# PEER pre-pass: three more spilled blocks, expert-block matmuls issued in quarters between gate-scatter steps, and block 0's routing tail moved past the scatter loop

A Trainium2 kernel in Tile, reviewed for correctness before it was run.

## The reference

~~~python
import math
import jax, jax.numpy as jnp
from jax import lax
import numpy as np
D_MODEL = 1024
BATCH = 1
SEQ = 512
DEPTH = 1
PLE_DIM = 256
D_MIX = D_MODEL
D_SSM = D_MIX // 2
SSM_GROUP = 16
N_SSM_GROUPS = D_SSM // SSM_GROUP
SSM_STATE = 64
D_SGU = D_MIX - D_SSM
SGU_CHUNK = 128
N_SGU_HEADS = 4
SGU_HEAD_DIM = D_SGU // N_SGU_HEADS
D_IN = D_SSM + 2 * D_SGU
PEER_HEADS = 8
PEER_NKEYS = 128
PEER_NEXPERTS = PEER_NKEYS * PEER_NKEYS
PEER_TOPK = 16
PEER_HALF = 128
PEER_QDIM = 2 * PEER_HALF
PEER_BLOCK = 128
EPS = 1e-6
kernel_name = "hymba_s5_sgu_peer_block"
def _gelu(x):
    return jax.nn.gelu(x, approximate=False)
def _rmsnorm(x, g):
    x32 = x.astype(jnp.float32)
    y = x32 * lax.rsqrt(jnp.mean(x32 * x32, axis=-1, keepdims=True) + EPS)
    return (y * g.astype(jnp.float32)).astype(x.dtype)
def _s5(xs, a_re, a_im, log_dt, b_re, b_im, c_re, c_im, d):
    bsz, s, _ = xs.shape
    f32 = jnp.float32
    u = xs.astype(f32).reshape(bsz, s, N_SSM_GROUPS, SSM_GROUP)
    lam_re, lam_im = a_re.astype(f32), a_im.astype(f32)
    dt = jnp.exp(log_dt.astype(f32))[:, None]
    mag = jnp.exp(lam_re * dt)
    ang = lam_im * dt
    abar_re, abar_im = mag * jnp.cos(ang), mag * jnp.sin(ang)
    nr, ni = abar_re - 1.0, abar_im
    den = lam_re * lam_re + lam_im * lam_im
    coef_re = (nr * lam_re + ni * lam_im) / den
    coef_im = (ni * lam_re - nr * lam_im) / den
    br, bi = b_re.astype(f32), b_im.astype(f32)
    bbar_re = coef_re[..., None] * br - coef_im[..., None] * bi
    bbar_im = coef_re[..., None] * bi + coef_im[..., None] * br
    bu_re = jnp.einsum('bsgc,gpc->sbgp', u, bbar_re)
    bu_im = jnp.einsum('bsgc,gpc->sbgp', u, bbar_im)
    a_s_re = jnp.broadcast_to(abar_re[None, None], (s, 1, N_SSM_GROUPS, SSM_STATE))
    a_s_im = jnp.broadcast_to(abar_im[None, None], (s, 1, N_SSM_GROUPS, SSM_STATE))
    def combine(e1, e2):
        a1r, a1i, b1r, b1i = e1
        a2r, a2i, b2r, b2i = e2
        ar = a1r * a2r - a1i * a2i
        ai = a1r * a2i + a1i * a2r
        bo_r = a2r * b1r - a2i * b1i + b2r
        bo_i = a2r * b1i + a2i * b1r + b2i
        return ar, ai, bo_r, bo_i
    _, _, h_re, h_im = lax.associative_scan(combine, (a_s_re, a_s_im, bu_re, bu_im), axis=0)
    y = (jnp.einsum('sbgp,gcp->bsgc', h_re, c_re.astype(f32))
         - jnp.einsum('sbgp,gcp->bsgc', h_im, c_im.astype(f32)))
    y = y + d.astype(f32).reshape(N_SSM_GROUPS, SSM_GROUP) * u
    return y.reshape(bsz, s, D_SSM).astype(xs.dtype)
def _sgu(u, v, ln_g, ln_b, ws, bs):
    bsz, s, _ = u.shape
    nc = s // SGU_CHUNK
    u = _gelu(u)
    v = _gelu(v)
    v32 = v.astype(jnp.float32).reshape(bsz, s, N_SGU_HEADS, SGU_HEAD_DIM)
    mu = jnp.mean(v32, axis=-1, keepdims=True)
    var = jnp.mean(jnp.square(v32 - mu), axis=-1, keepdims=True)
    vn = ((v32 - mu) * lax.rsqrt(var + EPS)
          * ln_g.astype(jnp.float32).reshape(N_SGU_HEADS, SGU_HEAD_DIM)
          + ln_b.astype(jnp.float32).reshape(N_SGU_HEADS, SGU_HEAD_DIM)).astype(u.dtype)
    vc = vn.reshape(bsz, nc, SGU_CHUNK, N_SGU_HEADS, SGU_HEAD_DIM)
    causal = jnp.tril(jnp.ones((SGU_CHUNK, SGU_CHUNK), dtype=bool))
    wsm = jnp.where(causal[None], ws, jnp.zeros_like(ws))
    mixed = jnp.einsum('hts,bcshd->bcthd', wsm, vc) + bs.T[None, None, :, :, None]
    return u * mixed.reshape(bsz, s, D_SGU).astype(u.dtype)
def _peer(xn, wq, keys, u_tab, v_tab):
    bsz, s, d = xn.shape
    t = bsz * s
    xt = xn.reshape(t, d)
    q = (xt @ wq).reshape(t, PEER_HEADS, 2, PEER_HALF)
    sc = jnp.einsum('thkd,hknd->thkn', q, keys).astype(jnp.float32)
    s1, i1 = lax.top_k(sc[:, :, 0], PEER_TOPK)
    s2, i2 = lax.top_k(sc[:, :, 1], PEER_TOPK)
    cand = (s1[..., :, None] + s2[..., None, :]).reshape(t, PEER_HEADS, PEER_TOPK * PEER_TOPK)
    top_s, ci = lax.top_k(cand, PEER_TOPK)
    ia, ib = ci // PEER_TOPK, ci % PEER_TOPK
    experts = (jnp.take_along_axis(i1, ia, axis=-1) * PEER_NKEYS
               + jnp.take_along_axis(i2, ib, axis=-1))
    gates = jax.nn.softmax(top_s, axis=-1).astype(xn.dtype)
    nb = t // PEER_BLOCK
    def block(args):
        xb, eb, gb = args
        ub = u_tab[eb]
        act = _gelu(jnp.einsum('td,thkd->thk', xb, ub)) * gb
        vb = v_tab[eb]
        return jnp.einsum('thk,thkd->td', act, vb)
    y = lax.map(block, (xt.reshape(nb, PEER_BLOCK, d),
                        experts.reshape(nb, PEER_BLOCK, PEER_HEADS, PEER_TOPK),
                        gates.reshape(nb, PEER_BLOCK, PEER_HEADS, PEER_TOPK)))
    return y.reshape(bsz, s, d)
def setup_inputs(seed: int = 0) -> dict:
    key = jax.random.key(seed)
    ks = jax.random.split(key, 32)
    n = jax.random.normal
    L, D = DEPTH, D_MODEL
    G, P, C = N_SSM_GROUPS, SSM_STATE, SSM_GROUP
    a_im = jnp.broadcast_to(jnp.pi * jnp.arange(P, dtype=jnp.float32), (L, G, P))
    return {
        "x": n(ks[0], (BATCH, SEQ, D), jnp.float32),
        "p": n(ks[1], (DEPTH, BATCH, SEQ, PLE_DIM), jnp.float32),
        "ln_mix_g": 1.0 + 0.02 * n(ks[2], (L, D), jnp.float32),
        "w_in": n(ks[3], (L, D, D_IN), jnp.float32) * D ** -0.5,
        "s5_a_re": -0.5 + 0.01 * n(ks[4], (L, G, P), jnp.float32),
        "s5_a_im": a_im + 0.01 * n(ks[5], (L, G, P), jnp.float32),
        "s5_log_dt": jax.random.uniform(ks[6], (L, G), jnp.float32, math.log(1e-3), math.log(1e-1)),
        "s5_b_re": n(ks[7], (L, G, P, C), jnp.float32) * (2 * C) ** -0.5,
        "s5_b_im": n(ks[8], (L, G, P, C), jnp.float32) * (2 * C) ** -0.5,
        "s5_c_re": n(ks[9], (L, G, C, P), jnp.float32) * (2 * P) ** -0.5,
        "s5_c_im": n(ks[10], (L, G, C, P), jnp.float32) * (2 * P) ** -0.5,
        "s5_d": n(ks[11], (L, D_SSM), jnp.float32),
        "glu_w": n(ks[12], (L, D_SSM, D_SSM), jnp.float32) * D_SSM ** -0.5,
        "glu_b": 0.02 * n(ks[13], (L, D_SSM), jnp.float32),
        "sgu_ln_g": 1.0 + 0.02 * n(ks[14], (L, D_SGU), jnp.float32),
        "sgu_ln_b": 0.02 * n(ks[15], (L, D_SGU), jnp.float32),
        "sgu_ws": n(ks[16], (L, N_SGU_HEADS, SGU_CHUNK, SGU_CHUNK), jnp.float32) * SGU_CHUNK ** -0.5,
        "sgu_b": 1.0 + 0.02 * n(ks[17], (L, N_SGU_HEADS, SGU_CHUNK), jnp.float32),
        "out_norm_ssm": 1.0 + 0.02 * n(ks[18], (L, D_SSM), jnp.float32),
        "out_norm_sgu": 1.0 + 0.02 * n(ks[19], (L, D_SGU), jnp.float32),
        "w_out": n(ks[20], (L, D_MIX, D), jnp.float32) * D_MIX ** -0.5,
        "ln_ffn_g": 1.0 + 0.02 * n(ks[21], (L, D), jnp.float32),
        "peer_wq": n(ks[22], (L, D, PEER_HEADS * PEER_QDIM), jnp.float32) * D ** -0.5,
        "peer_keys": n(ks[23], (L, PEER_HEADS, 2, PEER_NKEYS, PEER_HALF), jnp.float32) * PEER_HALF ** -0.5,
        "peer_u": n(ks[24], (L, PEER_NEXPERTS, D), jnp.float32) * D ** -0.5,
        "peer_v": n(ks[25], (L, PEER_NEXPERTS, D), jnp.float32) * PEER_HEADS ** -0.5,
        "ple_norm_g": 1.0 + 0.02 * n(ks[26], (L, D), jnp.float32),
        "ple_w_gate": n(ks[27], (L, D, D), jnp.float32) * D ** -0.5,
        "ple_w_proj": n(ks[28], (L, PLE_DIM, D), jnp.float32) * PLE_DIM ** -0.5,
        "final_g": 1.0 + 0.02 * n(ks[29], (D,), jnp.float32),
    }
def reference(x, p, ln_mix_g, w_in, s5_a_re, s5_a_im, s5_log_dt, s5_b_re, s5_b_im,
              s5_c_re, s5_c_im, s5_d, glu_w, glu_b, sgu_ln_g, sgu_ln_b, sgu_ws, sgu_b,
              out_norm_ssm, out_norm_sgu, w_out, ln_ffn_g, peer_wq, peer_keys, peer_u,
              peer_v, ple_norm_g, ple_w_gate, ple_w_proj, final_g):
    h = x
    for i in range(DEPTH):
        xn = _rmsnorm(h, ln_mix_g[i])
        z = xn @ w_in[i]
        xs = z[..., :D_SSM]
        u = z[..., D_SSM:D_SSM + D_SGU]
        v = z[..., D_SSM + D_SGU:]
        ys = _s5(xs, s5_a_re[i], s5_a_im[i], s5_log_dt[i], s5_b_re[i], s5_b_im[i],
                 s5_c_re[i], s5_c_im[i], s5_d[i])
        ys = _gelu(ys)
        ys = ys * jax.nn.sigmoid(ys @ glu_w[i] + glu_b[i])
        yg = _sgu(u, v, sgu_ln_g[i], sgu_ln_b[i], sgu_ws[i], sgu_b[i])
        mix = jnp.concatenate([_rmsnorm(ys, out_norm_ssm[i]),
                               _rmsnorm(yg, out_norm_sgu[i])], axis=-1)
        h = h + mix @ w_out[i]
        hn = _rmsnorm(h, ln_ffn_g[i])
        h = h + _peer(hn, peer_wq[i], peer_keys[i], peer_u[i], peer_v[i])
        gate = jax.nn.sigmoid(_rmsnorm(h, ple_norm_g[i]) @ ple_w_gate[i])
        h = h + gate * (p[i] @ ple_w_proj[i])
    return _rmsnorm(h, final_g)
_first_inputs = setup_inputs
def setup_inputs(seed=0):
    import zlib
    import numpy as np
    out = dict(_first_inputs(seed))
    spreads = {}
    factors = {}
    for name, (base, spread) in spreads.items():
        noise = np.random.default_rng([zlib.crc32(name.encode()), seed]).standard_normal(out[name].shape)
        drawn = base * np.exp(spread * noise) if base else spread * noise
        out[name] = __import__('jax').numpy.asarray(drawn.astype(out[name].dtype))
    for name, factor in factors.items():
        out[name] = (out[name] * factor).astype(out[name].dtype)
    return out
_narrow_inputs = setup_inputs
def setup_inputs(seed=0):
    out = dict(_narrow_inputs(seed))
    wider = {'s5_a_re': 12.0,
     'glu_b': 6.8,
     'sgu_ln_g': 5.98,
     'sgu_ln_b': 6.24,
     'sgu_b': 5.02,
     'out_norm_ssm': 4.05,
     'out_norm_sgu': 4.09,
     'ln_ffn_g': 3.33,
     'ple_norm_g': 12.0,
     'final_g': 3.3}
    for name, times in wider.items():
        mean = out[name].mean()
        out[name] = (mean + times * (out[name] - mean)).astype(out[name].dtype)
    return out
_drawn_inputs = setup_inputs
def setup_inputs(seed=0):
    import zlib
    import numpy as np
    out = dict(_drawn_inputs(seed))
    spreads = {}
    factors = {}
    for name, (base, spread) in spreads.items():
        noise = np.random.default_rng([zlib.crc32(name.encode()), seed]).standard_normal(out[name].shape)
        drawn = base * np.exp(spread * noise) if base else spread * noise
        out[name] = __import__('jax').numpy.asarray(drawn.astype(out[name].dtype))
    for name, factor in factors.items():
        out[name] = (out[name] * factor).astype(out[name].dtype)
    return out
~~~

## The kernel before

This version passed the check below.

Parts that the change does not touch are left out, as marked.

~~~python
import math
from contextlib import ExitStack, nullcontext
import concourse.bass as bass
import concourse.tile as tile
from concourse import mybir
from concourse.masks import make_identity
from concourse._compat import with_exitstack
F32 = mybir.dt.float32
F32R = mybir.dt.float32r
BF16 = mybir.dt.bfloat16
I32 = mybir.dt.int32
U32 = mybir.dt.uint32
AF = mybir.ActivationFunctionType
ALU = mybir.AluOpType
AX = mybir.AxisListType
PSUM = bass.MemoryType.PSUM
P = 128
D = 1024
T = 512
NT = T // P
ND = D // P
DS = 512
NF = DS // P
NPAIR = 16
L = 4
NJ = T // L
H = 8
K = 16
NK = 128
EPS = 1e-6
NEG = -3.0e38
MAGIC = 12582912.0
NS = 128
TD = T - NS
TC = 32
NDC = TD // TC
RG = 4
AHEAD = 40
NAHEAD = AHEAD + 2
HB = 4
NSC = 12
WB = 6
W8 = 4
BACK = "VVVV"
SCE = "VVVV"
WARM = 0
XNA = (0, 1, 2, 3)
U4S = "VVVV"
PR = {"bc": -100, "glu": 100, "pj": -250, "po": -20, "q": -200, "r": -400, "rhos": -150, "s0": 50, "tab": 150, "uw": -100, "wglu": 100, "wog": 300, "wos": 150, "x": -20}
RENG = "VVVV"
UEV = "AAAA"
LNE = "VVVV"
TG = 8
OB = 2
GBEG = 3
GEND = 8
WGE = "VVVVV"
TR = 2
W7 = "V"
SPC = 6
LASTP = slice(512, 768), slice(768, D)
SEND = 6
VPRE = 16
PRE0 = 18
PRE = 33
SPILL = 21
GPIECE = 256
FLEAD = 24
PREX = 2
PREY = 1
FAR = [AHEAD + 4 + i * (NK - 24 - AHEAD) // SPILL for i in range(SPILL)]
NPRE = AHEAD + SPILL
PREM = PRE + PREX + PREY
UORD = []
for _i in range(AHEAD):
    UORD.append(_i)
    if _i % 2 == 0 or _i < AHEAD - 4 and len(UORD) - _i - 1 < SPILL - (AHEAD - 4 - _i) // 2:
        if len(UORD) - _i - 1 < SPILL:
            UORD.append(FAR[len(UORD) - _i - 1])
UORD += [_b for _b in range(NK) if _b not in UORD]
assert sorted(UORD) == list(range(NK)) and set(UORD[:NPRE]) == set(range(AHEAD)) | set(FAR)
COLS = {}
_o = 0
# ... lines 84 to 87 left out
NCOL = _o
ROWS = {"ln_g": (0, 512), "ln_b": (512, 512), "ffn": (1024, 1024), "fin": (2048, 1024)}
NROW = 3072
NCAND = 16 + 7 * 8 + 8
@with_exitstack
def tile_hybrid_block(ctx: ExitStack, tc: tile.TileContext, x, p_t, cols_d, rows_d, w_in, s5_b, s5_c, glu_w, ws_t,
                      w_out, wq, keys_t, uv, ut, ple_wg, ple_wp, out):
    nc = tc.nc
    V, S, G, PE = nc.vector, nc.scalar, nc.gpsimd, nc.tensor
    base = ctx.enter_context(tc.tile_pool(name="base", bufs=1))
    ident = base.tile([P, P], F32, name="ident")
    make_identity(nc, ident)
    cols = base.tile([P, NCOL], F32, name="cols")
    nc.sync.dma_start(cols, cols_d)
    mhalf = base.tile([P, 16], F32, name="mhalf")
    G.memset(mhalf, -0.5)
    ones = base.tile([P, 2], F32, name="ones")
    G.memset(ones, 1.0)
    def col(name, j=0, n=1):
        o, _ = COLS[name]
        return cols[:, o + j:o + j + n]
    def row_tile(pool, name, t=None):
        o, n = ROWS[name]
        if t is None:
            t = pool.tile([P, n], F32, name="row_" + name)
        nc.sync.dma_start(t, bass.AP(tensor=rows_d.tensor, offset=rows_d.offset + o, ap=[[0, P], [1, n]]))
        return t
    def prio(name):
        return tc.high_priority(PR[name]) if PR.get(name) else nullcontext()
    small = ctx.enter_context(tc.tile_pool(name="small", bufs=4))
    ctx.enter_context(tc.manual_schedule())
    psums = ExitStack()
    psa, psb = (psums.enter_context(tc.tile_pool(name=n, bufs=4, space=PSUM)) for n in ("psa", "psb"))
    ps = psb
    def pst(name, pool=None):
        return (pool or ps).tile([P, 512], F32, name=name, tag="ps")
    def rstd_of(ss, n, inv):
        r = small.tile([P, n], F32, name="rstd", tag=f"rstd{n}")
        G.tensor_scalar(r, ss, inv, EPS, op0=ALU.mult, op1=ALU.add)
        G.tensor_tensor(r, r, mhalf[:, :n], op=ALU.pow)
        return r
    def mm3(o, lhs, rhs, start, stop):
        (lh, ll), (rh, rl) = lhs, rhs
# ... lines 131 to 133 left out
    def split_sb(hi, lo, src, eng=None, piece=GPIECE):
        S.copy(hi, src)
        if eng is not G:
            V.tensor_tensor(lo, src, hi.bitcast(F32), op=ALU.subtract)
            return
        h, l, s = (a if len(a.shape) == 2 else a.rearrange("p a b -> p (a b)") for a in (hi.bitcast(F32), lo, src))
        for o in range(0, l.shape[1], piece):
            sl = slice(o, o + piece)
# ... lines 142 to 145 left out
    def w_load(src, nk, n):
        w = stage.tile([P, nk, n], F32, name="wstage", tag="wstage")
        nc.sync.dma_start(w, src.rearrange("(a p) n -> p a n", p=P))
        return w
    def w_split(w, pool, name, eng, tag=None, bufs=1):
        nk, n = w.shape[1], w.shape[2]
        hi = pool.tile([P, nk, n], F32R, name=name + "h", tag=(tag or name) + "h", bufs=bufs)
        lo = pool.tile([P, nk, n], F32R, name=name + "l", tag=(tag or name) + "l", bufs=bufs)
        split_sb(hi, lo, w, eng)
        return [(hi[:, a, :], lo[:, a, :]) for a in range(nk)]
    def cmul(e, o_re, o_im, ar, ai, br, bi, t1):
        e.tensor_tensor(t1, ai, bi, op=ALU.mult)
# ... lines 158 to 162 left out
    dpool = ctx.enter_context(tc.tile_pool(name="dram", bufs=1, space=bass.MemoryType.DRAM))
    hs_ = ExitStack()
    hsb = hs_.enter_context(tc.tile_pool(name="hsb", bufs=1, side="right")).tile([P, NT, D], F32, name="hsb")
    front = ExitStack()
    fp = front.enter_context(tc.tile_pool(name="front", bufs=1))
    stage = front.enter_context(tc.tile_pool(name="stage", bufs=WB))
    s5 = ExitStack()
    sp = s5.enter_context(tc.tile_pool(name="s5", bufs=1, side="right"))
    fw = s5.enter_context(tc.tile_pool(name="fw", bufs=2, side="right"))
    win = ExitStack()
    wp = win.enter_context(tc.tile_pool(name="win", bufs=1))
    ysT = [fp.tile([P, T], F32, name=f"ysT{f}") for f in range(NF)]
    gu_ = fp.tile([P, NT, 512], F32, name="gu")
    gu = [gu_[:, i, :] for i in range(NT)]
    gv = [fp.tile([P, 512], F32, name=f"gv{i}") for i in range(NT)]
    u4 = sp.tile([P, NPAIR, NJ], F32, name="u4")
    b_pad = sp.tile([P, 2, NPAIR, 32], F32, name="b_pad")
    c_pad = sp.tile([P, 2, NPAIR, 32], F32, name="c_pad")
    w_proj = gu_.rearrange("p (a b) n -> p a (b n)", a=2)
    NW = 3 * ND // 2 + 2 + 2 * NF
    loads = [("z", cc) for cc in range(ND // 2)] + [("v", cc) for cc in range(ND // 2)] + [("g", 0), ("g", 2)] \
        + [("u", cc) for cc in range(ND // 2)] + [("o", c) for c in range(2 * NF)]
    WT, ORD = {}, list(loads)
    def load(n=NW):
        while loads and n and (len(ORD) - len(loads) < WB or ORD[len(ORD) - len(loads) - WB] not in WT):
            kind, c = k = loads.pop(0)
            if kind == "o":
                WT[k] = w_load(w_out[c * P:(c + 1) * P, :], 1, D)
# ... lines 191 to 207 left out
    wsm = fp.tile([P, NF, P], F32, name="wsm")
    nc.sync.dma_start(wsm, ws_t)
    mt = sp.tile([P, L, 32], F32, name="mt")
    mj = sp.tile([P, NJ // NT], F32, name="mj")
    xr4 = sp.tile([P, NT, NJ // NT], F32, name="xr4")
    xr = fp.tile([P, NT], F32, name="xr")
# ... lines 214 to 221 left out
    G.tensor_tensor(xr4, mj[:, None, :].to_broadcast([P, NT, NJ // NT]), xr[:, :, None].to_broadcast([P, NT, NJ // NT]),
                    op=ALU.mult)
    pts = [pst("ptr", psa if c in XNA else psb) for c in range(ND)]
    xn = [wp.tile([P, T], F32, name=f"xn{c}") for c in range(ND)]
    for i in range(NT):
        for c in range(ND):
            PE.transpose(pts[c][:, i * P:(i + 1) * P], hsb[:, i, c * P:(c + 1) * P], ident)
    for c in range(ND):
        S.activation(xn[c], pts[c], AF.Copy, scale=col("ln_mix", c))
    class Later:
        def __init__(self):
            self.ops = []
        def __getattr__(self, name):
            return lambda *a, **k: self.ops.append((name, a, k))
        def play(self, n):
            for name, a, k in self.ops[:n]:
                getattr(V, name)(*a, **k)
            del self.ops[:n]
    def play(a, b, upto=0):
        while len(a.ops) > upto:
            a.play(1)
            b.play(1)
    pq = [P, NPAIR]
    W = V
    cnt = [0]
    def pt16(name=None):
        cnt[0] += 1
        return sp.tile(pq, F32, name=name or f"s5p{cnt[0]}")
# ... lines 250 to 260 left out
    def exp16(src, name):
        xx, n, r, q = (sp.tile(pq, F32, name=f"e{z}", tag=f"e{z}") for z in "xnrq")
# ... lines 263 to 272 left out
        ni = sp.tile(pq, I32, name="eni", tag="eni")
        W.tensor_copy(ni, n)
        o = pt16(name)
        g_tt(o, q, ni.bitcast(F32), ALU.mult)
        return o
    lam_re, lam_im = col("a_re", 0, 16), col("a_im", 0, 16)
    dt = exp16(col("log_dt", 0, 16), "dt")
    ca, cb = Later(), Later()
    W = ca
# ... lines 282 to 284 left out
    W = cb
# ... lines 286 to 312 left out
    play(ca, cb)
    cb.play(len(cb.ops))
    W = ca
    pwr = sp.tile([P, NPAIR, L], F32, name="pwr")
    pwi = sp.tile([P, NPAIR, L], F32, name="pwi")
# ... lines 318 to 326 left out
    def csquare(src):
# ... lines 328 to 336 left out
        g_tt(o[1], o[1], t3, ALU.mult)
        return o
    nr, den, co_re, co_im = pt16(), pt16(), pt16(), pt16()
    g_ts(nr, pw[1][0], -1.0, None, ALU.add)
# ... lines 341 to 352 left out
    rc = sp.tile([P, NPAIR, NJ], F32, name="rc")
    rs = sp.tile([P, NPAIR, NJ], F32, name="rs")
    G.memset(rc[:, :, 0:1], 1.0)
    G.memset(rs[:, :, 0:1], 0.0)
    def tables(e):
        tt = fw.tile([P, 3 * 4 * NJ], F32, name="tt", tag="sc", bufs=1)[:, 0:NPAIR * NJ // 2].rearrange(
# ... lines 359 to 367 left out
    W = cb
# ... lines 369 to 372 left out
    prr, pri = (sp.tile([P, NPAIR, L - 1], F32, name=f"pr{z}") for z in "ri")
# ... lines 374 to 376 left out
    skip = sp.tile([P, NPAIR, 32], F32, name="skip")
    G.tensor_tensor(skip, ident[:, None, (L - 1) * 32:].to_broadcast([P, NPAIR, 32]),
                    col("d", 0, 16)[:, :, None].to_broadcast([P, NPAIR, 32]), op=ALU.mult)
    rhos = sp.tile([P, NPAIR, NJ], F32, name="rhos")
# ... lines 381 to 383 left out
    RR, QQ, WW, TT, PV, GG, HH = {}, {}, {}, {}, {}, {}, {}
    def s5_r(g, e):
        g4 = slice(4 * g, 4 * g + 4)
        rr, ri = (fw.tile([P, 4, L, 32], F32, name=f"rr{z}", bufs=2) for z in "ri")
        t3 = fw.tile([P, 4, L - 1, 32], F32, name="t3")
# ... lines 389 to 396 left out
    def s5_q(g, V=V):
        g4 = slice(4 * g, 4 * g + 4)
        qr, nqi = (fw.tile([P, 4, L, 32], F32, name=f"q{z}") for z in "ri")
        tq = fw.tile([P, 4, L, 32], F32, name="tq", bufs=1)
# ... lines 401 to 409 left out
    def s5_par(g):
        rr, ri = RR.pop(g)
        flat = lambda a: a.rearrange("p t c -> p (t c)")
        t4 = fw.tile([P, 4, L, 32], F32, name="t4", bufs=3)
# ... lines 414 to 420 left out
        w4 = [fw.tile([P, 4, P], F32, name=f"w4{z}") for z in "ri"]
# ... lines 422 to 439 left out
    def s5_scan(g):
# ... lines 441 to 443 left out
        sc = fw.tile([P, 3 * 4 * NJ], F32, name="sc", bufs=1).rearrange("p (z q j) -> p z q j", z=3, q=4)
        dre, dim_, tm = (sc[:, z] for z in range(3))
        gre, gim = (fw.tile([P, 4, NJ], F32, name=f"sg{z}", bufs=2) for z in range(2))
# ... lines 447 to 460 left out
    def s5_back(g, e):
        gre, gim = GG.pop(g)
        hre, him = (fw.tile([P, 4, NJ], F32, name=f"hs{z}", bufs=1) for z in range(2))
        tm2 = fw.tile([P, 4, NJ], F32, name="tm2", bufs=1)
# ... lines 465 to 493 left out
    pjd = dpool.tile([NT, P, D], F32, name="pjd")
    def filler():
        for k in range(2 * NT):
            i, o = divmod(k, 2)
            pj = pst("pj", psa)
            for c in range(2):
                PE.matmul(pj, ysT[c][:, i * P:(i + 1) * P], w_proj[:, c, o * 512:(o + 1) * 512], start=c == 0, stop=c == 1)
# ... lines 501 to 505 left out
        for kind, dst in (("v", gv), ("u", gu)):
            ph = [pst("pz", psa) for _ in range(NT)]
            for cc in range(ND // 2):
                w = WT.pop((kind, cc))
                for i in range(NT):
                    for a in range(2):
                        c = 2 * cc + a
                        PE.matmul(ph[i], xn[c][:, i * P:(i + 1) * P], w[:, a, :], start=c == 0, stop=c == ND - 1)
                        if c == ND - 1:
                            S.activation(dst[i], ph[i], AF.Gelu, scale=xr[:, i:i + 1])
                        yield
# ... lines 517 to 521 left out
    def norm_v(i):
        st = small.tile([P, NF, 6], F32, name="bnst")
        mv = small.tile([P, NF, 2], F32, name="bnmv")
# ... lines 525 to 527 left out
        r = small.tile([P, NF], F32, name="lnr")
        G.tensor_scalar(r, mv[:, :, 1], 1.0, EPS, op0=ALU.mult, op1=ALU.add)
        G.tensor_tensor(r, r, mhalf[:, :NF], op=ALU.pow)
        return mv, r
    def norm_v2(i, mv, r):
        for h in range(NF):
# ... lines 534 to 540 left out
    z_mm(1)
    px = pst("px")[:, 0:P]
    PE.matmul(px, mt.rearrange("p t c -> p (t c)"), xr4.rearrange("p i j -> p (i j)"), start=True, stop=True)
    x4 = sp.tile([P, NJ], F32, name="x4")
# ... lines 545 to 554 left out
    u4_copy(0)
    cb.play(len(cb.ops) - 2)
    u4_scale(0)
    cb.play(2)
# ... lines 559 to 575 left out
    for c in (0, 2):
        w_glu += w_split(WT.pop(("g", c)), fp, f"wglu{c}", V)
        load()
    s5_back(0, "V")
# ... lines 580 to 604 left out
    rp_ = late.enter_context(tc.tile_pool(name="late", bufs=1, side="right"))
    ysp = []
    def ys_split(f):
        hi, lo = (rp_.tile([P, T], F32R, name=f"ys{z}{f}") for z in "hl")
# ... lines 609 to 611 left out
    def wo_split(c):
        wo[c] = w_split(WT.pop(("o", c)), rp_, f"wo{c}", V)[0]
        load()
    mixs = []
    def glu_mm(fo):
        pg = pst("pg")
        for f in range(NF):
            wh, wl = w_glu[f]
            mm3(pg, (wh[:, fo * P:(fo + 1) * P], wl[:, fo * P:(fo + 1) * P]), ysp[f], f == 0, f == NF - 1)
        return pg
    def glu_gate(fo, pg):
        sg = rp_.tile([P, T], F32, name="sg", bufs=3)
        S.activation(sg, pg, AF.Sigmoid, bias=col("glu_b", fo))
        V.tensor_tensor(ysT[fo], ysT[fo], sg, op=ALU.mult)
    def glu_mix(fo):
        hi, lo = (rp_.tile([P, T], F32R, name=f"mix{z}{fo}") for z in "hl")
# ... lines 628 to 630 left out
    def mix_v(i):
        pm = pst("pm")
        for h in range(NF):
            PE.matmul(pm[:, h * P:(h + 1) * P], wsm[:, h, :], gv[i][:, h * P:(h + 1) * P], start=True, stop=True)
        return pm
    def mix_v2(i, pm):
        for h in range(NF):
            sl = slice(h * P, (h + 1) * P)
            V.scalar_tensor_tensor(gu[i][:, sl], pm[:, sl], col("bs", h), gu[i][:, sl], op0=ALU.add, op1=ALU.mult)
        ss = small.tile([P, 1], F32, name="ssg")
        S.activation(gv[i], gu[i], AF.Square, accum_out=ss)
        return rstd_of(ss, 1, 1.0 / DS)
    def out_mm(mix, c0, i, o):
        po = pst("po", psa)
        for c in range(NF):
            mh, ml = mix[c]
            wh, wl = wo[c0 + c]
            mm3(po, (mh[:, i * P:(i + 1) * P], ml[:, i * P:(i + 1) * P]),
                (wh[:, o * 512:(o + 1) * 512], wl[:, o * 512:(o + 1) * 512]), c == 0, c == NF - 1)
        return po
    fill(12)
    norm_v2(0, *nv[0])
# ... lines 653 to 669 left out
    mp = mid.enter_context(tc.tile_pool(name="mid", bufs=1))
    norm_v2(3, *nv[3])
    wo_split(2)
    wo_split(3)
    prs = pst("prs")
    for i in range(NT):
        for f in range(NF):
            PE.matmul(prs[:, 2 * i:2 * i + 2], ysT[f][:, i * P:(i + 1) * P], ones, start=f == 0, stop=f == NF - 1)
    rss = small.tile([P, 2 * NT], F32, name="rss")
# ... lines 679 to 686 left out
    hss = small.tile([P, 2 * NT], F32, name="hss")
# ... lines 688 to 691 left out
    def po_g(i):
# ... lines 693 to 696 left out
        r = small.tile([P, 1], F32, name="rstd", tag="rstd1")
# ... lines 698 to 704 left out
    for k in range(1, 6):
        po_s(*divmod(k, 2))
    mixg = []
    for c in range(NF):
        pt = pst("ptr")
        for i in range(NT):
            PE.transpose(pt[:, i * P:(i + 1) * P], gu[i][:, c * P:(c + 1) * P], ident)
        hi, lo = (mp.tile([P, T], F32R, name=f"mixg{z}{c}") for z in "hl")
        split_scaled(hi, lo, pt, col("on_sgu", c))
        mixg.append((hi, lo))
    for k in range(6, 8):
        po_s(*divmod(k, 2))
    for i in range(NT):
        po_g(i)
# ... lines 719 to 722 left out
    ps = ctx.enter_context(tc.tile_pool(name="ps", bufs=6, space=PSUM, reuse_waits="tile"))
    ps2 = ctx.enter_context(tc.tile_pool(name="ps2", bufs=2, space=PSUM, reuse_waits="tile"))
    peer = ExitStack()
    hrow0 = peer.enter_context(tc.tile_pool(name="hrow0", bufs=1)).tile([P, D], F32, name="hrow0")
    ub = peer.enter_context(tc.tile_pool(name="ub", bufs=2))
    pp = peer.enter_context(tc.tile_pool(name="peer", bufs=1))
    idx = pp.tile([P, H * K], I32, name="idx")
    gates = [pp.tile([P, H * K], F32, name="gate0")]
    gab = peer.enter_context(tc.tile_pool(name="gab", bufs=1)).tile([P, NAHEAD * TD], F32, name="gab")
    hd = dpool.tile([NT, P, D], F32, name="hd")
    gd = dpool.tile([P, NK // RG, NDC, RG * TC], F32, name="gd")
    fard = dpool.tile([SPILL, P, TD], F32, name="fard")
    ret = ExitStack()
    rp = ret.enter_context(tc.tile_pool(name="ret", bufs=1))
    keyno = rp.tile([P, TG // 2, NK, 2], BF16, name="keyno")
    fr = ret.enter_context(tc.tile_pool(name="far", bufs=2))
    qs = ExitStack()
    qp = qs.enter_context(tc.tile_pool(name="qp", bufs=1))
    iota = qp.tile([P, NK], F32, name="iota")
    G.iota(iota, pattern=[[1, NK]], base=0, channel_multiplier=0, allow_small_or_imprecise_dtypes=True)
    gates += [qp.tile([P, H * K], F32, name=f"gate{i}") for i in range(1, NT)]
    i12 = [qp.tile([P, 2, H * K], F32, name=f"i12_{i}") for i in range(NT)]
    tops = [qp.tile([P, H, K], F32, name=f"tops{i}") for i in range(NT)]
    number = qp.tile([P, K, K], BF16, name="number")
    qw = qs.enter_context(tc.tile_pool(name="qw", bufs=2))
    rw = qs.enter_context(tc.tile_pool(name="retw", bufs=2))
    ga, BS, QT = {}, {}, {}
    NB = 2 * H + NK
    def b_load(n):
        if n < NB:
            BS[n] = ub.tile([P, ND, P], F32, name="ust", bufs=3)
            nc.sync.dma_start(BS[n], wq[n] if n < 2 * H else ut[UORD[n - 2 * H]])
    def b_split(n, eng=G):
        if n < NB:
            hi = ub.tile([P, ND, P], F32R, name="uh")
            lo = ub.tile([P, ND, P], F32R, name="ul")
            split_sb(hi, lo, BS[n], eng if n < 2 * H + NPRE else V)
            BS[n] = hi, lo
    CAST = {}
    def b_cast(n):
        CAST[n] = ub.tile([P, ND, P], F32R, name="uh")
        S.copy(CAST[n], BS[n])
    def b_rest(n):
        hi = CAST.pop(n)
        lo = ub.tile([P, ND, P], F32R, name="ul")
        V.tensor_tensor(lo, BS[n], hi.bitcast(F32), op=ALU.subtract)
        BS[n] = hi, lo
    def b_mm(n):
        if n >= NB:
            return
        hi, lo = BS.pop(n)
        p_ = pst("pq", ps2)
        t0 = 0 if n < 2 * H else NS
        for c in range(ND):
            mm3(p_[:, 0:T - t0], (hi[:, c, :], lo[:, c, :]), (hn[c][0][:, t0:T], hn[c][1][:, t0:T]), c == 0, c == ND - 1)
        if n < 2 * H:
            QT[n] = qw.tile([P, T], F32, name="qt")
            S.copy(QT[n], p_)
        else:
            n = UORD[n - 2 * H]
            if n in FAR:
                t = fr.tile([P, TD], F32, name="far")
                S.activation(t, p_[:, 0:TD], AF.Gelu)
                nc.sync.dma_start(fard[FAR.index(n)], t)
            else:
                ga[n] = slot(n)
                S.activation(ga[n], p_[:, 0:TD], AF.Gelu)
    def slot(n):
        z = (n - NK) % NAHEAD
        return gab[:, z * TD:(z + 1) * TD]
    def far_load(n):
        ga[n] = slot(n)
        nc.sync.dma_start(ga[n], fard[FAR.index(n)])
    def b_step(n):
        b_load(n + 3)
        if n + 1 in CAST:
            b_rest(n + 1)
        else:
            b_split(n + 1)
        b_mm(n)
        if PREM <= n + 2 - 2 * H <= NPRE:
            b_cast(n + 2)
    keys = qw.tile([P, 2 * H, NK], F32, name="keys", bufs=1)
    hrow = [hrow0, *(ub.tile([P, D], F32, name="hrow" + z, tag=z) for z in ("uh", "ul")), gab[:, D:2 * D]]
    for n in range(3):
        b_load(n)
    g_ffn = row_tile(None, "ffn", gab[:, 0:D])
    nc.sync.dma_start(keys, keys_t)
# ... lines 811 to 814 left out
    hn4 = [[pp.tile([P, 4, T], F32R, name=f"hn{z}{c}") for z in "hl"] for c in range(2)]
    hn = [[a[:, c % 4, :] for a in hn4[c // 4]] for c in range(ND)]
    b_split(0, V)
    pts = [pst("ptr", ps2 if c < 2 else ps) for c in range(ND)]
    for c, i in [(c, i) for c in range(ND) for i in range(NT - 1)] + [(c, NT - 1) for c in range(ND)]:
        PE.transpose(pts[c][:, i * P:(i + 1) * P], hrow[i][:, c * P:(c + 1) * P], ident)
    for c in range(ND):
        if c == SPC:
            b_split(1)
# ... lines 824 to 828 left out
    def top16(lists):
        lists = [(v, d, x, rw.tile([P, P], F32, name="scr", bufs=4)[:, 0:x.shape[-1]]) for v, d, x in lists]
# ... lines 831 to 840 left out
    def choose(i, h0, s16, i16, between=None):
        fid = rw.tile([P, 2, HB, K], BF16, name="fid")
        V.tensor_copy(fid, i16.rearrange("p h z k -> p z h k"))
        cand = rw.tile([P, HB, NCAND], F32, name="cand")
# ... lines 845 to 850 left out
        ci = rw.tile([P, HB, K], U32, name="ci")
# ... lines 852 to 854 left out
        pos, ia, t8 = (rw.tile([P, HB, K], F32, name=n) for n in ("pos", "ia", "t8"))
        iab = rw.tile([P, 2, HB, K], BF16, name="iab")
# ... lines 857 to 868 left out
        oh = rw.tile(shp, BF16, name="oh", bufs=1)
        V.tensor_tensor(oh, number[:, None].to_broadcast(shp), flat(iab)[:, :, None, :].to_broadcast(shp), op=ALU.is_equal)
        V.tensor_tensor(oh, oh, flat(fid)[:, :, :, None].to_broadcast(shp), op=ALU.mult)
        n = K // 2
        while n > 1:
            V.tensor_tensor(oh[:, :, 0:n], oh[:, :, 0:n], oh[:, :, n:2 * n], op=ALU.add)
            n //= 2
        V.tensor_tensor(i12[i][:, :, h0 * K:(h0 + HB) * K].rearrange("p z (h k) -> p z h k", h=HB),
                        oh[:, :, 0].rearrange("p (z h) k -> p z h k", z=2), oh[:, :, 1].rearrange("p (z h) k -> p z h k", z=2),
                        op=ALU.add)
# ... lines 879 to 881 left out
    def softmax_b(i):
        g3 = gates[i].rearrange("p (h k) -> p h k", h=H)
        zs = small.tile([P, H], F32, name="zs")
        V.tensor_reduce(zs, g3, axis=AX.X, op=ALU.add)
        V.reciprocal(zs, zs)
        V.tensor_tensor(g3, g3, zs[:, :, None].to_broadcast([P, H, K]), op=ALU.mult)
    order = list(range(NS // P, NT)) + list(range(NS // P))
    psc = {}
    b_load(3)
    b_mm(0)
    for blk in range(2 * H):
        b_step(blk + 1)
        h, b = divmod(blk, 2)
        hb = h // HB * HB
        if blk % (2 * HB) == 0:
            s16 = [rw.tile([P, HB, 2, K], F32, name=f"s16_{i}") for i in range(NT)]
            i16 = [rw.tile([P, HB, 2, K], U32, name=f"i16_{i}") for i in range(NT)]
        if b == 0:
            psc = [pst("psc") for _ in range(NT)]
        qt = QT.pop(blk)
        for i in range(NT):
            PE.matmul(psc[i][:, b * P:(b + 1) * P], qt[:, i * P:(i + 1) * P], keys[:, blk, :], start=True, stop=True)
        if b == 1:
            scs = {}
            for i in order:
                scs[i] = qw.tile([P, 2, P], F32, name="sc", bufs=NSC)
                S.copy(scs[i].rearrange("p a b -> p (a b)"), psc[i][:, 0:2 * P])
            for i in order:
                top16([(s16[i][:, h - hb, a, :], i16[i][:, h - hb, a, :], scs[i][:, a, :]) for a in range(2)])
            if hb == 0 and h == HB - 1:
                first = [(i, hb, s16[i], i16[i]) for i in order]
            elif hb:
                choose(*first.pop(0))
    done = 1
    def ahead(upto):
        nonlocal done
        while done < upto:
            b_step(2 * H + done)
            done += 1
    ahead(PRE0)
    for n, i in enumerate(order):
        choose(i, hb, s16[i], i16[i], lambda: softmax_a(i))
        ahead(PRE0 + (n + 1) * (PRE - PRE0) // NT)
    for i in order:
        S.activation(gates[i], gates[i], AF.Exp)
    ahead(PRE + PREX)
    for i in order:
        softmax_b(i)
    V.scalar_tensor_tensor(idx, i12[0][:, 0], float(NK), i12[0][:, 1], op0=ALU.mult, op1=ALU.add)
    def slots(i):
        trp = pst("trp")
        for z, src in enumerate((i12[i][:, 0], i12[i][:, 1], gates[i])):
            PE.transpose(trp[:, z * P:(z + 1) * P], src, ident)
        keyn = rp.tile([P, P // TG, 2, TG], BF16, name=f"keyn{i}")
        gpart = rp.tile([P, P // TG, 3, TG], BF16, name=f"gpart{i}")
        rest = rw.tile([P, P], F32, name="scr", bufs=4)
        g = trp[:, 2 * P:3 * P].rearrange("p (g t) -> p g t", t=TG)
        left = rest.rearrange("p (g t) -> p g t", t=TG)
# ... lines 940 to 943 left out
        V.tensor_tensor(gpart[:, :, 2], left, gpart[:, :, 1], op=ALU.subtract)
        return keyn, gpart
    trs = {i: slots(i) for i in range(NS // P, NT)}
    qs.close()
    lp = ExitStack()
    vg = lp.enter_context(tc.tile_pool(name="vg", bufs=2, side="right"))
    VS, AS, GS, GR = {}, {}, {}, {}
    def v_load(r):
        st = vg.tile([P, D], F32, name="vst")
        nc.sync.dma_start(st, uv[r * P:(r + 1) * P, D:])
        VS[r] = st
    def g_load(r, n=NDC):
        if r % RG == 0:
            gr = vg.tile([P, NDC, RG, TC], F32, name="gread")
# ... lines 958 to 960 left out
    gw = gs.enter_context(tc.tile_pool(name="gw", bufs=2))
    steps = [(i, c, t0) for i in range(NS // P, NT) for c in range(P // TC) for t0 in range(0, TC, 4)]
    OH = {}
    def one_hots(n):
        i, c, t0 = steps[n * TG // 4]
        keyn, gpart = trs[i]
        g = (c * TC + t0) // TG
        o = gw.tile([P, 4, TG // 2, NK, 2], BF16, name="onehot", bufs=OB)
        flat = lambda a: a.rearrange("p z t r e -> p (z t) r e")
        two, three = [P, TG, NK, 2], [P, 3 * TG // 2, NK, 2]
        pairs = lambda a: a[:, g].rearrange("p z (t e) -> p (z t) e", e=2)[:, :, None, :]
        V.tensor_tensor(o[:, 2:4], keyno[:, None].to_broadcast([P, 2, TG // 2, NK, 2]), pairs(keyn).to_broadcast(two),
                        op=ALU.is_equal)
        V.tensor_tensor(flat(o[:, 0:3]), o[:, 2:3].to_broadcast([P, 3, TG // 2, NK, 2]), pairs(gpart).to_broadcast(three),
                        op=ALU.mult)
        OH[n] = o
    one_hots(0)
    ahead(PREM)
    for n, (i, c, t0) in enumerate(steps):
        gn, ga0 = n * 4 // TG, n * 4 % TG
        if ga0 == 0 and (gn + 1) * TG < 4 * len(steps):
            one_hots(gn + 1)
        if n == len(steps) - VPRE:
            v_load(0)
            v_load(1)
        if t0 == 0:
            stg = gw.tile([P, NK, TC], F32, name="stg")
        pg = pst("pgm")
        o = OH[gn]
        for a in range(4):
            for z in range(3):
                t, e = divmod(ga0 + a, 2)
                PE.matmul(pg[:, a * P:(a + 1) * P], o[:, 3, t, :, e], o[:, z, t, :, e], start=z == 0, stop=z == 2)
        S.copy(stg[:, :, t0:t0 + 4].rearrange("p r t -> p t r"), pg.rearrange("p (t r) -> p t r", t=4))
        if n == len(steps) - 1:
            V.tensor_copy(GR[0][:, NDC - 1], stg[:, 0:RG, :])
        if t0 + 4 == TC:
            nc.sync.dma_start(gd[:, :, (i * P - NS) // TC + c, :], stg.rearrange("p (a r) t -> p a (r t)", r=RG))
            if n == len(steps) - 1 - TC // 4:
                g_load(0, NDC - 1)
        ahead(PREM + (n + 1) * (NPRE - 1 - PREM) // len(steps))
    gs.close()
    ret.close()
    vb = lp.enter_context(tc.tile_pool(name="vb", bufs=2, reuse_waits="tile"))
    gp = lp.enter_context(tc.tile_pool(name="gath", bufs=3, reuse_waits="tile"))
    sg_ = lp.enter_context(tc.tile_pool(name="sparse", bufs=1, reuse_waits="tile"))
    y0 = sg_.tile([P, D], F32, name="y0", tag="y0")
    dots, act = (sg_.tile([P, H * K], F32, name=n) for n in ("dots", "act"))
    yp = [[pst("yp") for o in range(2)] for i in range(TD // P)]
    def gather(r):
        gt = gp.tile([P, 2 * D], F32, name="g")
        G.indirect_dma_start(out=gt, out_offset=None, in_=uv,
                             in_offset=bass.IndirectOffsetOnAxis(ap=idx[:, r:r + 1], axis=0))
        GS[r] = gt
    def v_split(r):
        st = VS[r]
        vh = vb.tile([P, D], F32R, name="vh")
        vl = vb.tile([P, D], F32R, name="vl")
        split_sb(vh, vl, st, V)
        VS[r] = vh, vl
    def a_gate(r):
        if r < NK:
            a3 = ga[r].rearrange("p (c t) -> p c t", c=NDC)
            V.tensor_tensor(a3, a3, GR[r // RG][:, :, r % RG, :], op=ALU.mult)
    def a_split(r):
        a_ = ga.pop(r)
        ah = vb.tile([P, TD], F32R, name="ah")
        al = vb.tile([P, TD], F32R, name="al")
        split_sb(ah, al, a_, V)
        AS[r] = ah, al
    def y_mm(r):
        ah, al = AS.pop(r)
        vh, vl = VS.pop(r)
        for i in range(TD // P):
            for o in range(2):
# ... lines 1036 to 1042 left out
    def y_step(k):
        t = GS.pop(k)
        if k == 0:
            V.tensor_scalar(y0, t[:, D:], act[:, 0:1], None, op0=ALU.mult)
# ... lines 1047 to 1049 left out
    def wg_load(c):
        BS[NB + c] = ub.tile([P, ND, P], F32, name="ust", bufs=3).rearrange("p a b -> p (a b)")
        nc.sync.dma_start(BS[NB + c], ple_wg[c * P:(c + 1) * P, :])
    def wg_split(c, eng):
        eng = {"V": V, "G": G}[eng]
        if c < 2:
            hi, lo = (ub.tile([P, ND, P], F32R, name=z).rearrange("p a b -> p (a b)") for z in ("uh", "ul"))
        elif c == 5:
            hi = vg.tile([P, NDC * RG * TC], F32R, name="gread")[:, 0:D]
            lo = sg_.tile([P, D], F32R, name="wg5l", tag="y0")
        elif c < 5:
            g2 = gp.tile([P, 2 * D], F32R, name="g")
            hi, lo = g2[:, 0:D], g2[:, D:]
        else:
            hi, lo = (vb.tile([P, D], F32R, name=z) for z in ("vh", "vl"))
        w = BS.pop(NB + c)
        if eng is G:
            S.activation(w, w, AF.Copy, scale=col("ple", c))
# ... lines 1068 to 1071 left out
    def t_rows(i, c, pool=None):
        pt = pst("ptr", pool)
        for a in range(4):
            PE.transpose(pt[:, a * P:(a + 1) * P], hsb[:, i, (4 * c + a) * P:(4 * c + a + 1) * P], ident)
        hi, lo = (a[:, :, i * P:(i + 1) * P] for a in hn4[c])
        split_sb(hi, lo, pt.rearrange("p (a t) -> p a t", a=4))
    def t_norm(i):
        ss = small.tile([P, 1], F32, name="sst")
        junk = vg.tile([P, D], F32, name="vst")
        S.activation(junk, hsb[:, i, :], AF.Square, accum_out=ss)
        hr_t[i] = rstd_of(ss, 1, 1.0 / D)
    def t_gate(i, sl, pool=None):
        pg = pst("pg", pool)[:, 0:sl.stop - sl.start]
        for c in range(ND):
            hh, hl = hn[c]
            wh, wl = WG[c]
            mm3(pg, (hh[:, i * P:(i + 1) * P], hl[:, i * P:(i + 1) * P]), (wh[:, sl], wl[:, sl]), c == 0, c == ND - 1)
        return pg
    def pj_load(i):
        PJ[i] = ub.tile([P, ND, P], F32, name="ust", bufs=3).rearrange("p a b -> p (a b)")
        nc.sync.dma_start(PJ[i], pjd[i])
    def t_out(i, parts, pgs):
        pj, hs = PJ.pop(i), hsb[:, i, :]
        ss = small.tile([P, 4], F32, name="ssf")
        r = small.tile([P, 1], F32, name="rstd", tag="rstd1")
        for o, (sl, pg) in enumerate(zip(parts, pgs)):
            sg = vg.tile([P, D], F32, name="vst")[:, 0:sl.stop - sl.start]
# ... lines 1099 to 1102 left out
            V.tensor_tensor(pj[:, sl], hs[:, sl], hrow0[:, sl], op=ALU.mult)
            G.tensor_scalar(ss[:, o:o + 1] if o + 1 < len(parts) else r, ss[:, o:o + 1], 1.0 / D,
                            ss[:, o - 1:o] if o else EPS, op0=ALU.mult, op1=ALU.add)
        G.tensor_tensor(r, r, mhalf[:, :1], op=ALU.pow)
        for o in range(2):
# ... lines 1108 to 1112 left out
            nc.sync.dma_start(out[i * P:(i + 1) * P, sl], pj[:, sl])
    ns = [min(NK, NPRE + -(-(r + 1) * (NK - NPRE) // (NK - SEND))) for r in range(NK)]
    ks = []
    for r in range(NK):
# ... lines 1117 to 1120 left out
    kg = kd = 0
    nb = NPRE
    a_gate(0)
    a_split(0)
    v_split(0)
    a_gate(1)
    ahead(NPRE)
    for r in range(NK):
        if r + 2 < NK:
            v_load(r + 2)
        if r + 4 < NK:
            g_load(r + 4)
        if r + FLEAD in FAR:
            far_load(r + FLEAD)
        s0 = nb
        while nb < ns[r]:
            n = 2 * H + nb
            b_load(n + 3)
            if n + 3 >= NB:
                wg_load(n + 3 - NB)
            nb += 1
        while kg < min(NK, ks[r] + 2):
            gather(kg)
            kg += 1
# ... lines 1145 to 1148 left out
        for n in range(s0, nb):
            assert UORD[n] - NAHEAD < r
            b_split(2 * H + n + 1)
            b_mm(2 * H + n)
        k0 = kd
        while kd < ks[r]:
            dot_step(kd)
            kd += 1
# ... lines 1157 to 1172 left out
        if j == TR:
            t_rows(0, 0, ps2)
            t_rows(0, 1, ps2)
        if j == TR + 1:
            t_norm(0)
# ... lines 1178 to 1191 left out
    halves = [slice(0, 512), slice(512, D)]
    pgs = [t_gate(0, halves[0], ps2)]
    for i in range(1, NT):
        for c in range(2):
            t_rows(i, c)
        if i == 1:
            pgs.append(t_gate(0, halves[1], ps2))
    for i in range(1, NT):
        t_norm(i)
# ... lines 1201 to 1207 left out
_INS = ["x", "p_t", "cols", "rows", "w_in", "s5_b", "s5_c", "glu_w", "ws_t", "w_out", "wq", "keys_t", "uv", "ut", "ple_wg",
        "ple_wp"]
def _layout(i):
    import numpy as np
    z = {k: np.asarray(v) for k, v in i.items()}
    def colw(a):
        return a.reshape(-1, P).T
    def state(a):
        return a.reshape(NPAIR, 2, 64).transpose(1, 2, 0).reshape(P, NPAIR)
    o = {"x": z["x"][0], "p_t": z["p"][0, 0].T}
    d4 = np.broadcast_to(z["s5_d"][0].reshape(NPAIR, 32).T[None], (L, 32, NPAIR)).reshape(P, NPAIR)
# ... lines 1219 to 1224 left out
    def pad(re, im):
        a = np.zeros((2, 64, 2, NPAIR, 2, 16), re.dtype)
        for k, m in enumerate((re, im)):
            m = m.reshape(NPAIR, 2, 64, 16)
            for g in range(2):
                a[g, :, k, :, g, :] = m[:, g].transpose(1, 0, 2)
        return a.reshape(P, 2, NPAIR, 32)
    o["s5_b"] = pad(z["s5_b_re"][0], z["s5_b_im"][0])
    o["s5_c"] = pad(z["s5_c_re"][0].transpose(0, 2, 1), z["s5_c_im"][0].transpose(0, 2, 1))
    o["glu_w"] = z["glu_w"][0]
    o["ws_t"] = z["sgu_ws"][0].transpose(2, 0, 1)
    o["w_out"] = z["w_out"][0]
    o["wq"] = z["peer_wq"][0].reshape(ND, P, 2 * H, P).transpose(2, 1, 0, 3)
    o["keys_t"] = z["peer_keys"][0].reshape(2 * H, NK, P).transpose(2, 0, 1)
    o["uv"] = np.concatenate([z["peer_u"][0], z["peer_v"][0]], axis=1)
    o["ut"] = z["peer_u"][0].reshape(NK, NK, ND, P).transpose(0, 3, 2, 1)
    o["ple_wg"] = z["ple_w_gate"][0]
    o["ple_wp"] = z["ple_w_proj"][0]
    return {k: np.ascontiguousarray(v) for k, v in o.items()}
def kernel(**inputs):
    import numpy as np
# ... lines 1246 to 1252 left out
    for name in _INS:
        a = lay[name]
        arrays[f"in_{name}"] = a
        args.append(nc.dram_tensor(f"in_{name}", a.shape, _mybir.dt.from_np(a.dtype), kind="ExternalInput").ap())
    args.append(nc.dram_tensor("out_0", (T, D), F32, kind="ExternalOutput").ap())
    with _tile.TileContext(nc) as tc:
        tile_hybrid_block(tc, *args)
    r = _run(nc, [arrays], core_ids=[0])
    return r.results[0]["out_0"].reshape(1, T, D)
~~~

## The change

The change keeps TensorE better fed while the gate matrix is built from one-hot products. It raises the spilled expert blocks from 21 to 24 and cuts each block's 24 matmuls into four groups, issued evenly between the 96 scatter steps, with the low-part subtraction for the next block placed at the third group. Token block 0 feeds only the gather path, so its softmax normalisation and expert index move behind the scatter loop to clear VectorE before the one-hots begin. The first gate read-back is also issued later, close to where its last chunk is patched in.

~~~diff
--- before.py
+++ after.py
@@ -62,13 +62,14 @@
 SEND = 6
 VPRE = 16
 PRE0 = 18
 PRE = 33
-SPILL = 21
+SPILL = 24
 GPIECE = 256
 FLEAD = 24
-PREX = 2
+PREX = 3
 PREY = 1
+HOLD = 2
 FAR = [AHEAD + 4 + i * (NK - 24 - AHEAD) // SPILL for i in range(SPILL)]
 NPRE = AHEAD + SPILL
 PREM = PRE + PREX + PREY
 UORD = []
@@ -766,16 +767,22 @@
         hi = CAST.pop(n)
         lo = ub.tile([P, ND, P], F32R, name="ul")
         V.tensor_tensor(lo, BS[n], hi.bitcast(F32), op=ALU.subtract)
         BS[n] = hi, lo
-    def b_mm(n):
+    PQ = {}
+    def b_mm(n, c0=0, c1=ND):
         if n >= NB:
             return
-        hi, lo = BS.pop(n)
-        p_ = pst("pq", ps2)
+        if c0 == 0:
+            PQ[n] = pst("pq", ps2)
+        hi, lo = BS[n]
+        p_ = PQ[n]
         t0 = 0 if n < 2 * H else NS
-        for c in range(ND):
+        for c in range(c0, c1):
             mm3(p_[:, 0:T - t0], (hi[:, c, :], lo[:, c, :]), (hn[c][0][:, t0:T], hn[c][1][:, t0:T]), c == 0, c == ND - 1)
+        if c1 < ND:
+            return
+        del BS[n], PQ[n]
         if n < 2 * H:
             QT[n] = qw.tile([P, T], F32, name="qt")
             S.copy(QT[n], p_)
         else:
@@ -924,11 +931,10 @@
         ahead(PRE0 + (n + 1) * (PRE - PRE0) // NT)
     for i in order:
         S.activation(gates[i], gates[i], AF.Exp)
     ahead(PRE + PREX)
-    for i in order:
+    for i in order[:-1]:
         softmax_b(i)
-    V.scalar_tensor_tensor(idx, i12[0][:, 0], float(NK), i12[0][:, 1], op0=ALU.mult, op1=ALU.add)
     def slots(i):
         trp = pst("trp")
         for z, src in enumerate((i12[i][:, 0], i12[i][:, 1], gates[i])):
             PE.transpose(trp[:, z * P:(z + 1) * P], src, ident)
@@ -975,15 +981,32 @@
                         op=ALU.mult)
         OH[n] = o
     one_hots(0)
     ahead(PREM)
+    quarter = 4 * PREM
+    def quarters(upto):
+        nonlocal quarter, done
+        while quarter < upto:
+            b, q = divmod(quarter, 4)
+            n = 2 * H + b
+            if q == 0:
+                b_load(n + 3)
+            if q == HOLD:
+                b_rest(n + 1)
+            b_mm(n, 2 * q, 2 * q + 2)
+            if q == 3:
+                b_cast(n + 2)
+                done += 1
+            quarter += 1
     for n, (i, c, t0) in enumerate(steps):
         gn, ga0 = n * 4 // TG, n * 4 % TG
         if ga0 == 0 and (gn + 1) * TG < 4 * len(steps):
             one_hots(gn + 1)
         if n == len(steps) - VPRE:
             v_load(0)
             v_load(1)
+        if n == len(steps) - 2:
+            g_load(0, NDC - 1)
         if t0 == 0:
             stg = gw.tile([P, NK, TC], F32, name="stg")
         pg = pst("pgm")
         o = OH[gn]
@@ -995,11 +1018,11 @@
         if n == len(steps) - 1:
             V.tensor_copy(GR[0][:, NDC - 1], stg[:, 0:RG, :])
         if t0 + 4 == TC:
             nc.sync.dma_start(gd[:, :, (i * P - NS) // TC + c, :], stg.rearrange("p (a r) t -> p a (r t)", r=RG))
-            if n == len(steps) - 1 - TC // 4:
-                g_load(0, NDC - 1)
-        ahead(PREM + (n + 1) * (NPRE - 1 - PREM) // len(steps))
+        quarters(4 * PREM + (n + 1) * 4 * (NPRE - 1 - PREM) // len(steps))
+    softmax_b(order[-1])
+    V.scalar_tensor_tensor(idx, i12[0][:, 0], float(NK), i12[0][:, 1], op0=ALU.mult, op1=ALU.add)
     gs.close()
     ret.close()
     vb = lp.enter_context(tc.tile_pool(name="vb", bufs=2, reuse_waits="tile"))
     gp = lp.enter_context(tc.tile_pool(name="gath", bufs=3, reuse_waits="tile"))
~~~

## The check

The check is the build for the chip, then a run in the instruction-level simulator with its race detector on. The run must end, and the outputs must be finite and agree with the reference within bounds. The ways it can end:

A. it passes
B. a data race: two accesses to the same memory (SBUF, PSUM or DRAM) that nothing orders, a PSUM bank conflict among them
C. a semaphore race: a wait that different increments can meet, or an increment or clear that is not ordered with a wait and can change what the wait sees
D. deadlock or hang: instructions wait on each other for ever, whether the build finds the cycle, the simulator stops, or the run times out
E. NaN or inf turns up in an output or on the way
F. wrong values: finite, but they differ from the reference by more than the check allows
G. a read of memory that was never written or still holds another tile's data, or an access out of bounds
H. the build refuses the kernel: no space, an operand or instruction that the hardware rules do not allow, or a check of the builder such as low-precision accumulation
I. the chip stops the program with an error

## The review, before the run

**Schedule constants.** With `SPILL = 24`, `FAR` is `44 + i*64//24`. Its entries are distinct and the last is 105. The `UORD` loop has appended 24 far blocks by `_i = 34`, so the first 64 entries are blocks 0..39 plus `FAR`, and the assert holds. `UORD[60:64]` is 36..39, so the block run by `ahead(NPRE)` after `ret.close()` never takes a tile from the closed `far` pool. `fard` is sized by `SPILL`. `far_load(n)` at r = n-24 reuses the `gab` slot of block n-42, which has already been consumed. `assert UORD[n] - NAHEAD < r` also holds: for example, at r = 80 the newest block is 106, and 64 < 80.

**Quarter counts.** `PREM = 37` and there are 96 steps. The target ends at 148 + 104 = 252 = 4*63, so `done` is 63 = `NPRE - 1` and `ahead(NPRE)` does exactly one more block. On entry `BS[37]` is split and `CAST` holds 38. For each block, `b_rest(n + 1)` at q = 2 consumes the cast and `b_cast(n + 2)` at q = 3 refills it. The last cast is 64, and the final `b_step` rests it. `ust` holds n+1, n+2 and n+3, which is three tiles for `bufs=3`. `uh` and `ul` never need more than two.

**PSUM.** `PQ[n]` stays open over four quarters while `pgm` matmuls run. `pq` is a whole 2 KiB bank from `ps2` and `pgm` comes from `ps`. A start flag in one therefore cannot clear the other's written-bits. Start falls only at c = 0 and stop only at c = 7. The evacuation is behind `if c1 < ND: return`. Safe.

**Gate read-back.** `g_load(0, NDC - 1)` moves from step 87 to step 94. The eleven chunks it needs are stored by step 87, and `GR[0]` exists before the step-95 patch. `v_load` is untouched. Safe.

**Block 0's routing tail.** `order` is 1, 2, 3, 0, so `order[-1]` is 0. `slots` runs only for 1..3 and needs neither moved result. `gates[0]` lives in `pp` and `zs` in `small`, both still open, so `softmax_b(order[-1])` is safe. `idx` is in `pp`, and the first gather follows it.

The source of `idx` is not safe. `i12 = [qp.tile([P, 2, H * K], F32, name=f"i12_{i}") for i in range(NT)]` puts `i12[0]` in `qp`, and `qs.close()` ends `qp` right after `trs`. The moved `V.scalar_tensor_tensor(idx, i12[0][:, 0], ...)` now comes after that close and after all 96 steps.

In between, `gw` opens on the same side over the freed space. It holds 2 x 8 KiB of `onehot` and 2 x 16 KiB of `stg` per partition. By declaration order `i12_0` lies about 2 to 3 KiB into `qp`: `iota` plus three gates take 2048 bytes. If `gw` starts where `qp` did, those bytes fall inside the first `onehot` buffer.

A tile's release depends on all its accessors, and the last accessor of `i12_0` is now this VectorE instruction. The first VectorE write of `onehot` needs that space, yet under `manual_schedule()` it precedes the `idx` instruction on the same engine. `onehot` waits for the release, the release waits for `idx`, and `idx` stands behind `onehot`.

If the build instead frees the space at the close, `idx` reads one-hot products. That would be refused as another tile's bytes or would give wrong expert numbers. If the scheduler may pull the ready `idx` instruction forward, the kernel survives. No shown line copies `i12[0]` to a longer-lived pool.

**Numerics.** Accumulation order within each block is unchanged.

The `idx` line deserves the least trust.

A 0.17, B 0.05, C 0.01, D 0.28, E 0.01, F 0.08, G 0.24, H 0.15, I 0.01

Forecast: D

## The result

The version deadlocked.

~~~text
DeadlockException: Deadlock detected!
Tile ust_4952 (needed by I-4953, InstDMACopy from kernel.py::755) is waiting for a slot of tag 'ust' (without tag= or offset=, a tile's tag is its name) of pool 'ub' (bufs=3); all of that tag's slots are held by ust_4768, ust_4805, ust_4902.
If the tiles on a line above must be live at the same time, raise bufs= for their tag or give some of them another tag.
  line 1281, in kernel: with _tile.TileContext(nc) as tc:
~~~

## The repair

A later version passed the same check. Against the failing version:

~~~diff
--- before.py
+++ after.py
@@ -928,18 +928,19 @@
     ahead(PRE0)
     for n, i in enumerate(order):
         choose(i, hb, s16[i], i16[i], lambda: softmax_a(i))
         ahead(PRE0 + (n + 1) * (PRE - PRE0) // NT)
     for i in order:
         S.activation(gates[i], gates[i], AF.Exp)
     ahead(PRE + PREX)
     for i in order[:-1]:
         softmax_b(i)
+    V.scalar_tensor_tensor(idx, i12[0][:, 0], float(NK), i12[0][:, 1], op0=ALU.mult, op1=ALU.add)
     def slots(i):
         trp = pst("trp")
         for z, src in enumerate((i12[i][:, 0], i12[i][:, 1], gates[i])):
             PE.transpose(trp[:, z * P:(z + 1) * P], src, ident)
         keyn = rp.tile([P, P // TG, 2, TG], BF16, name=f"keyn{i}")
         gpart = rp.tile([P, P // TG, 3, TG], BF16, name=f"gpart{i}")
         rest = rw.tile([P, P], F32, name="scr", bufs=4)
         g = trp[:, 2 * P:3 * P].rearrange("p (g t) -> p g t", t=TG)
         left = rest.rearrange("p (g t) -> p g t", t=TG)
@@ -1015,19 +1016,18 @@
                 t, e = divmod(ga0 + a, 2)
                 PE.matmul(pg[:, a * P:(a + 1) * P], o[:, 3, t, :, e], o[:, z, t, :, e], start=z == 0, stop=z == 2)
         S.copy(stg[:, :, t0:t0 + 4].rearrange("p r t -> p t r"), pg.rearrange("p (t r) -> p t r", t=4))
         if n == len(steps) - 1:
             V.tensor_copy(GR[0][:, NDC - 1], stg[:, 0:RG, :])
         if t0 + 4 == TC:
             nc.sync.dma_start(gd[:, :, (i * P - NS) // TC + c, :], stg.rearrange("p (a r) t -> p a (r t)", r=RG))
         quarters(4 * PREM + (n + 1) * 4 * (NPRE - 1 - PREM) // len(steps))
     softmax_b(order[-1])
-    V.scalar_tensor_tensor(idx, i12[0][:, 0], float(NK), i12[0][:, 1], op0=ALU.mult, op1=ALU.add)
     gs.close()
     ret.close()
     vb = lp.enter_context(tc.tile_pool(name="vb", bufs=2, reuse_waits="tile"))
     gp = lp.enter_context(tc.tile_pool(name="gath", bufs=3, reuse_waits="tile"))
     sg_ = lp.enter_context(tc.tile_pool(name="sparse", bufs=1, reuse_waits="tile"))
     y0 = sg_.tile([P, D], F32, name="y0", tag="y0")
     dots, act = (sg_.tile([P, H * K], F32, name=n) for n in ("dots", "act"))
     yp = [[pst("yp") for o in range(2)] for i in range(TD // P)]
     def gather(r):
~~~

## Which parts matter

Each of these was run through the same check:

- only the part of the repair at lines 937 to 937 (from `def slots(i):`) of the failing version: deadlocked, as before
- only the part of the repair at lines 1024 to 1024 (from `V.scalar_tensor_tensor(idx, i12[0][:, 0], float(NK), i12[0][:, 1], op0`) of the failing version: was refused by the build ("  line 1280, in kernel: with _tile.TileContext(nc) as tc:")

## Why

**The cause.** The cause is the new place of one VectorE instruction. `V.scalar_tensor_tensor(idx, i12[0][:, 0], float(NK), i12[0][:, 1], ...)` used to run before `slots`. The change moved it behind the whole scatter loop. Its source comes from `i12 = [qp.tile([P, 2, H * K], F32, name=f"i12_{i}") for i in range(NT)]`, and `qs.close()` ends `qp` before `gw` is opened. A tile is released only after all its accessors, so the moved read keeps `i12_0` alive past the close of its pool.

**Code order.** The relevant steps are written in this order:
1. `qs.close()` ends `qp`.
2. `gw` opens.
3. `one_hots(0)` makes VectorE's first write of an `onehot` tile.
4. `ahead(PREM)` runs one block, including `b_rest` on VectorE.
5. The 96 scatter steps run.
6. The `idx` instruction runs.

By pool order the waiter is `onehot`, which needs space that `qp` held. The holder is `i12_0`, whose last reader stands later on the same engine. With VectorE kept in code order, neither can go first.

**Why the message names `ust`.** It reports a victim further down, and the numbers can be counted.
- `ahead(PRE + PREX)` ends with `b_step(51)`, which loads n = 54 and casts n = 53. `ahead(PREM)` then runs `b_step(52)`. It loads n = 55 into the slot freed by n = 52 and calls `b_rest(53)`.
- That `b_rest` is a VectorE subtraction reading the `ust` tile of n = 53. It stands behind `one_hots(0)`, so n = 53, 54 and 55 keep all three slots.
- In scatter step 0, `quarters(149)` calls `b_load(56)`, which finds no slot.

The tile numbers agree if tiles and instructions share one counter, as `ust_4952` and I-4953 suggest. From 4902 to 4952 is 50:
- `b_step(52)` takes 32: tile and DMA, `ul` tile and subtraction, `pq` tile and 24 matmuls, one activation, cast tile and copy.
- `one_hots(1)` takes 3.
- Step 0 takes 15: `stg`, `pg`, 12 matmuls and a copy.

So the waiter is n = 56 and the holders are n = 53, 54 and 55. The tool's hint to raise `bufs=` would not remove the late read.

**The repair.** The deletion of the late `idx` line removes the fault, because nothing then reads `i12_0` after `qs.close()`. The runs of parts show this. With only the early line added, the late read remains and the kernel deadlocks as before. With only the late line deleted, the build refuses the kernel. The likely reason is that `idx` is then never written although `gather` uses it, but the printed line does not say so.

The early line is therefore needed to produce `idx`, and the deletion breaks the cycle. Together they cure the fault; they do not silence a check.

**What is not involved.** These stay in the passing version: `SPILL = 24`, `PREX = 3`, `HOLD`, the quartered `b_mm`, the later `g_load`, and `softmax_b(order[-1])` after the loop. The last is harmless because `gates[0]` lives in `pp`, which is still open.

**Not settled.** The message does not print which later tile waited on the space of `i12_0`. The `onehot` link is inferred from pool order and from the stall's position. That `manual_schedule()` stops the scheduler from advancing the ready `idx` instruction is also inferred. Moving `i12[0]` into `pp` might also have worked; not run.

## On a chip

No program reaches a chip, because the builder finds the cycle while it schedules and allots slots. If the same waits were emitted, the chip would hang too: by the Trainium skill's TensorE page the VectorE queue is strict FIFO, so an instruction cannot wait for one that stands behind it on that engine. This rests on that page and on the code order; no chip run is shown.

## The review in hindsight

The review was right in both letter and cause. The deciding step was to check the pool of every operand of the moved lines. It cleared `gates[0]` as a `pp` tile, then found `i12[0]` in `qp`, closed by `qs.close()` before the new read. It stated the cycle as "`onehot` waits for the release, the release waits for `idx`, and `idx` stands behind `onehot`."

The `ust` count, "three tiles for `bufs=3`", is right for the steady state; the review did not carry it on to the stall it predicted. With VectorE stuck at `one_hots(0)`, `b_rest(53)` cannot run and `b_load(56)` in scatter step 0 finds no slot. That is the line the tool printed, and it could have been counted from the code.

A flaw is the spread of chances: 0.28 for D, with 0.24 left on G. The review itself had stated that release waits for all accessors, which speaks against the space being freed at the close while a read is still to come.

## What to carry to other kernels

When an instruction is moved later, look up the pool of each operand and check that no close of that pool now stands between. A late reader keeps its tile's space held, and a pool opened over that space can wait for an instruction that is written after its own first write on the same engine. The tag in a slot deadlock can be a victim: follow what would release the listed holders until an instruction is found that is blocked for another reason. Here a second, earlier write of the result did not help while the late read remained.
